# Moving the sliding-window pooling to GpSimd with its own scratch, an earlier release of the norm PSUM bank, and new schedule positions for the rotary stages

A Trainium2 kernel in raw Bass, reviewed for correctness before it was run.

## The reference

~~~python
import math
import jax, jax.numpy as jnp
from jax import lax
import numpy as np
D_MODEL = 2048
BATCH = 1
SEQ = 256
DEPTH = 2
N_META = 16
GRID_W = 64
Q_BLOCK = 128
MIX_WIDTH = D_MODEL
BRANCH_W = MIX_WIDTH // 4
EPS = 1e-6
ROPE_THETA = 500000.0
AXIAL_THETA = 10000.0
A_V_DIM = 128
A_HEADS = BRANCH_W // A_V_DIM
A_QK_DIM = A_V_DIM // 2
A_ROT = A_QK_DIM // 4
B_HEAD_DIM = 128
B_HEADS = BRANCH_W // B_HEAD_DIM
B_KV_HEADS = B_HEADS // 2
C_V_DIM = 128
C_HEADS = BRANCH_W // C_V_DIM
C_NOPE = 128
C_ROPE = 64
C_Q_LORA = 3 * D_MODEL // 16
C_KV_LORA = D_MODEL // 8
POOL_WINDOWS = (2, 4, 8, 16)
D_GROUPS = len(POOL_WINDOWS)
D_GROUP_DIM = BRANCH_W // D_GROUPS
IN_SIZES = (
    A_HEADS * 2 * A_QK_DIM,
    A_HEADS * 2 * A_QK_DIM,
    A_HEADS * A_V_DIM,
    BRANCH_W,
    B_HEADS * B_HEAD_DIM,
    B_KV_HEADS * B_HEAD_DIM,
    B_KV_HEADS * B_HEAD_DIM,
    BRANCH_W,
    C_Q_LORA,
    C_KV_LORA,
    C_ROPE,
    BRANCH_W,
    BRANCH_W,
    BRANCH_W,
)
IN_COLS = sum(IN_SIZES)
kernel_name = 'hybrid_parallel_heads_encoder'
def rms_norm(x, w):
    x32 = x.astype(jnp.float32)
    y = x32 * lax.rsqrt(jnp.mean(x32 * x32, axis=-1, keepdims=True) + EPS)
    return (y * w.astype(jnp.float32)).astype(x.dtype)
def rope_table(pos, dim, theta):
    inv = theta ** (-jnp.arange(0, dim, 2, dtype=jnp.float32) / dim)
    ang = pos.astype(jnp.float32)[:, None] * inv[None, :]
    return jnp.cos(ang), jnp.sin(ang)
def apply_rope(x, cos, sin):
    half = x.shape[-1] // 2
    x1, x2 = x[..., :half], x[..., half:]
    c = cos.astype(x.dtype)
    s = sin.astype(x.dtype)
    return jnp.concatenate([x1 * c - x2 * s, x1 * s + x2 * c], axis=-1)
def softmax32(s, scale):
    return jax.nn.softmax(s.astype(jnp.float32) * scale, axis=-1)
def over_query_blocks(attend, qs):
    meta = tuple(q[:, :N_META] for q in qs)
    def to_blocks(q):
        b, l = q.shape[:2]
        n = (l - N_META) // Q_BLOCK
        return jnp.moveaxis(q[:, N_META:].reshape(b, n, Q_BLOCK, *q.shape[2:]), 1, 0)
    blocks = tuple(to_blocks(q) for q in qs)
    out = lax.map(lambda qb: attend(*qb), blocks)
    out = jnp.moveaxis(out, 0, 1)
    out = out.reshape(out.shape[0], -1, *out.shape[3:])
    return jnp.concatenate([attend(*meta), out], axis=1)
def diff_attention(q_raw, k_raw, v_raw, q_norm_w, k_norm_w, lam_params, subln_w, lambda_init, cos, sin):
    b, l = q_raw.shape[:2]
    q = rms_norm(q_raw.reshape(b, l, A_HEADS, 2, A_QK_DIM), q_norm_w)
    k = rms_norm(k_raw.reshape(b, l, A_HEADS, 2, A_QK_DIM), k_norm_w)
    c, s = cos[:, None, None, :], sin[:, None, None, :]
    q = jnp.concatenate([apply_rope(q[..., :A_ROT], c, s), q[..., A_ROT:]], axis=-1)
    k = jnp.concatenate([apply_rope(k[..., :A_ROT], c, s), k[..., A_ROT:]], axis=-1)
    v = v_raw.reshape(b, l, A_HEADS, A_V_DIM)
    lp = lam_params.astype(jnp.float32)
    lam = jnp.exp(jnp.sum(lp[0] * lp[1])) - jnp.exp(jnp.sum(lp[2] * lp[3])) + lambda_init
    scale = A_QK_DIM ** -0.5
    def attend(qb):
        p = softmax32(jnp.einsum('bqhmd,bkhmd->bhmqk', qb, k), scale)
        w = (p[:, :, 0] - lam * p[:, :, 1]).astype(v.dtype)
        return jnp.einsum('bhqk,bkhd->bqhd', w, v)
    o = over_query_blocks(attend, (q,))
    o = rms_norm(o, subln_w) * (1.0 - lambda_init)
    return o.reshape(b, l, BRANCH_W)
def axial_gqa(q_raw, k_raw, v_raw, q_norm_w, k_norm_w, cos_r, sin_r, cos_c, sin_c):
    b, l = q_raw.shape[:2]
    q = rms_norm(q_raw.reshape(b, l, B_HEADS, B_HEAD_DIM), q_norm_w)
    k = rms_norm(k_raw.reshape(b, l, B_KV_HEADS, B_HEAD_DIM), k_norm_w)
    v = v_raw.reshape(b, l, B_KV_HEADS, B_HEAD_DIM)
    half = B_HEAD_DIM // 2
    def axial(t):
        return jnp.concatenate([
            apply_rope(t[..., :half], cos_r[:, None, :], sin_r[:, None, :]),
            apply_rope(t[..., half:], cos_c[:, None, :], sin_c[:, None, :])], axis=-1)
    q, k = axial(q), axial(k)
    rep = B_HEADS // B_KV_HEADS
    scale = B_HEAD_DIM ** -0.5
    def attend(qb):
        bq, nq = qb.shape[:2]
        qg = qb.reshape(bq, nq, B_KV_HEADS, rep, B_HEAD_DIM)
        p = softmax32(jnp.einsum('bqgrd,bkgd->bgrqk', qg, k), scale).astype(v.dtype)
        return jnp.einsum('bgrqk,bkgd->bqgrd', p, v).reshape(bq, nq, BRANCH_W)
    return over_query_blocks(attend, (q,))
def latent_attention(cq_raw, ckv_raw, kr_raw, q_lat_w, kv_lat_w, w_uq, w_ukv, q_norm_w, k_norm_w, cos, sin):
    b, l = cq_raw.shape[:2]
    c_q = rms_norm(cq_raw, q_lat_w)
    c_kv = rms_norm(ckv_raw, kv_lat_w)
    q = jnp.einsum('blr,rn->bln', c_q, w_uq).reshape(b, l, C_HEADS, C_NOPE + C_ROPE)
    kv = jnp.einsum('blr,rn->bln', c_kv, w_ukv).reshape(b, l, C_HEADS, C_NOPE + C_V_DIM)
    q_nope = rms_norm(q[..., :C_NOPE], q_norm_w[:C_NOPE])
    q_rope = apply_rope(rms_norm(q[..., C_NOPE:], q_norm_w[C_NOPE:]), cos[:, None, :], sin[:, None, :])
    k_nope = rms_norm(kv[..., :C_NOPE], k_norm_w[:C_NOPE])
    v = kv[..., C_NOPE:]
    k_rope = apply_rope(rms_norm(kr_raw, k_norm_w[C_NOPE:]), cos, sin)
    scale = (C_NOPE + C_ROPE) ** -0.5
    def attend(qn, qr):
        s = (jnp.einsum('bqhd,bkhd->bhqk', qn, k_nope).astype(jnp.float32)
             + jnp.einsum('bqhd,bkd->bhqk', qr, k_rope).astype(jnp.float32))
        p = softmax32(s, scale).astype(v.dtype)
        return jnp.einsum('bhqk,bkhd->bqhd', p, v).reshape(qn.shape[0], qn.shape[1], BRANCH_W)
    return over_query_blocks(attend, (q_nope, q_rope))
def multiscale_pool(u, w_group, scale):
    b, l, _ = u.shape
    u32 = u.astype(jnp.float32)
    cs = jnp.concatenate([jnp.zeros((b, 1, BRANCH_W), jnp.float32), lax.cumsum(u32, axis=1)], axis=1)
    t = jnp.arange(l)
    outs = []
    for g, w in enumerate(POOL_WINDOWS):
        lo = jnp.clip(t - w // 2, 0, l)
        hi = jnp.clip(t + w - w // 2, 0, l)
        sl = slice(g * D_GROUP_DIM, (g + 1) * D_GROUP_DIM)
        csg = cs[..., sl]
        cnt = (hi - lo).astype(jnp.float32)[None, :, None]
        mean = (jnp.take(csg, hi, axis=1) - jnp.take(csg, lo, axis=1)) / cnt
        outs.append(mean - u32[..., sl])
    pooled = jnp.stack(outs, axis=2).astype(u.dtype)
    mixed = jnp.einsum('blgc,gcd->blgd', pooled, w_group).reshape(b, l, BRANCH_W)
    return mixed * scale
def hybrid_layer(x, norm_w, w_in, w_out, a_q_norm, a_k_norm, a_lambda, a_subln, b_q_norm, b_k_norm,
                 c_q_lat_norm, c_kv_lat_norm, c_w_uq, c_w_ukv, c_q_norm, c_k_norm, d_w_group, d_scale,
                 lambda_init, tabs):
    cos_a, sin_a, cos_r, sin_r, cos_c, sin_c, cos_m, sin_m = tabs
    h = rms_norm(x, norm_w)
    proj = jnp.einsum('bld,dn->bln', h, w_in)
    split_points = [int(v) for v in np.cumsum(IN_SIZES)[:-1]]
    (aq, ak, av, ag, bq, bk, bv, bg, cq, ckv, ckr, cg, du, dg) = jnp.split(proj, split_points, axis=-1)
    ya = diff_attention(aq, ak, av, a_q_norm, a_k_norm, a_lambda, a_subln, lambda_init, cos_a, sin_a)
    yb = axial_gqa(bq, bk, bv, b_q_norm, b_k_norm, cos_r, sin_r, cos_c, sin_c)
    yc = latent_attention(cq, ckv, ckr, c_q_lat_norm, c_kv_lat_norm, c_w_uq, c_w_ukv, c_q_norm, c_k_norm, cos_m, sin_m)
    yd = multiscale_pool(du, d_w_group, d_scale)
    y = jnp.concatenate([ya * jax.nn.silu(ag), yb * jax.nn.silu(bg),
                         yc * jax.nn.silu(cg), yd * jax.nn.silu(dg)], axis=-1)
    return x + jnp.einsum('bln,nd->bld', y, w_out)
def setup_inputs(seed: int = 0) -> dict:
    key = jax.random.key(seed)
    ks = jax.random.split(key, 24)
    f32 = jnp.float32
    def nrm(k, shape, scale):
        return jax.random.normal(k, shape, f32) * scale
    def gain(k, shape):
        return 1.0 + 0.02 * jax.random.normal(k, shape, f32)
    return {
        'x': nrm(ks[0], (BATCH, SEQ, D_MODEL), 1.0),
        'meta_tokens': nrm(ks[1], (N_META, D_MODEL), 1.0),
        'norm_w': gain(ks[2], (DEPTH, D_MODEL)),
        'w_in': nrm(ks[3], (DEPTH, D_MODEL, IN_COLS), D_MODEL ** -0.5),
        'w_out': nrm(ks[4], (DEPTH, MIX_WIDTH, D_MODEL), MIX_WIDTH ** -0.5),
        'a_q_norm': gain(ks[5], (DEPTH, A_QK_DIM)),
        'a_k_norm': gain(ks[6], (DEPTH, A_QK_DIM)),
        'a_lambda': nrm(ks[7], (DEPTH, 4, A_QK_DIM), 0.1),
        'a_subln': gain(ks[8], (DEPTH, A_V_DIM)),
        'b_q_norm': gain(ks[9], (DEPTH, B_HEAD_DIM)),
        'b_k_norm': gain(ks[10], (DEPTH, B_HEAD_DIM)),
        'c_q_lat_norm': gain(ks[11], (DEPTH, C_Q_LORA)),
        'c_kv_lat_norm': gain(ks[12], (DEPTH, C_KV_LORA)),
        'c_w_uq': nrm(ks[13], (DEPTH, C_Q_LORA, C_HEADS * (C_NOPE + C_ROPE)), C_Q_LORA ** -0.5),
        'c_w_ukv': nrm(ks[14], (DEPTH, C_KV_LORA, C_HEADS * (C_NOPE + C_V_DIM)), C_KV_LORA ** -0.5),
        'c_q_norm': gain(ks[15], (DEPTH, C_NOPE + C_ROPE)),
        'c_k_norm': gain(ks[16], (DEPTH, C_NOPE + C_ROPE)),
        'd_w_group': nrm(ks[17], (DEPTH, D_GROUPS, D_GROUP_DIM, D_GROUP_DIM), D_GROUP_DIM ** -0.5),
        'd_scale': gain(ks[18], (DEPTH, BRANCH_W)),
    }
def reference(x, meta_tokens, norm_w, w_in, w_out, a_q_norm, a_k_norm, a_lambda, a_subln, b_q_norm, b_k_norm,
              c_q_lat_norm, c_kv_lat_norm, c_w_uq, c_w_ukv, c_q_norm, c_k_norm, d_w_group, d_scale):
    b, n_tok, d = x.shape
    rows = n_tok // GRID_W
    l = N_META + n_tok
    h = jnp.concatenate([jnp.broadcast_to(meta_tokens[None].astype(x.dtype), (b, N_META, d)), x], axis=1)
    pos = jnp.arange(l, dtype=jnp.int32)
    cos_a, sin_a = rope_table(pos, A_ROT, ROPE_THETA)
    cos_m, sin_m = rope_table(pos, C_ROPE, ROPE_THETA)
    row_pos = jnp.concatenate([jnp.full((N_META,), -1, jnp.int32),
                               jnp.repeat(jnp.arange(rows, dtype=jnp.int32), GRID_W)])
    col_pos = jnp.concatenate([jnp.arange(N_META, dtype=jnp.int32),
                               jnp.tile(jnp.arange(GRID_W, dtype=jnp.int32), rows)])
    cos_r, sin_r = rope_table(row_pos, B_HEAD_DIM // 2, AXIAL_THETA)
    cos_c, sin_c = rope_table(col_pos, B_HEAD_DIM // 2, AXIAL_THETA)
    tabs = (cos_a, sin_a, cos_r, sin_r, cos_c, sin_c, cos_m, sin_m)
    for i in range(DEPTH):
        lambda_init = 0.8 - 0.6 * math.exp(-0.3 * i)
        h = hybrid_layer(h, norm_w[i], w_in[i], w_out[i], a_q_norm[i], a_k_norm[i], a_lambda[i], a_subln[i],
                         b_q_norm[i], b_k_norm[i], c_q_lat_norm[i], c_kv_lat_norm[i], c_w_uq[i], c_w_ukv[i],
                         c_q_norm[i], c_k_norm[i], d_w_group[i], d_scale[i], lambda_init, tabs)
    return h[:, N_META:]
_drawn_inputs = setup_inputs
def setup_inputs(seed=0):
    import zlib
    import numpy as np
    out = dict(_drawn_inputs(seed))
    spreads = {}
    factors = {'norm_w': 3.504,
     'a_q_norm': 8.0,
     'a_k_norm': 8.0,
     'a_subln': 30.103,
     'b_q_norm': 8.0,
     'b_k_norm': 8.0,
     'c_q_lat_norm': 8.0,
     'c_kv_lat_norm': 8.0,
     'c_q_norm': 8.0,
     'c_k_norm': 8.0,
     'd_scale': 8.0}
    for name, (base, spread) in spreads.items():
        noise = np.random.default_rng([zlib.crc32(name.encode()), seed]).standard_normal(out[name].shape)
        drawn = base * np.exp(spread * noise) if base else spread * noise
        out[name] = __import__('jax').numpy.asarray(drawn.astype(out[name].dtype))
    for name, factor in factors.items():
        out[name] = (out[name] * factor).astype(out[name].dtype)
    return out
~~~

## The kernel before

This version passed the check below.

Parts that the change does not touch are left out, as marked.

~~~python
import math
from contextlib import ExitStack
import numpy as np
from concourse import mybir
D_MODEL, SEQ, DEPTH, N_META, GRID_W = 2048, 256, 2, 16, 64
L = N_META + SEQ
EPS = 1e-6
KT = D_MODEL // 128
CK = 4
CHUNK = CK * 256
N_PAIRS = 23
O_PAIRS = D_MODEL // 256
U_CHUNKS = 5
LEAD_PAIRS = 4
SLOTS = 4 * N_PAIRS + U_CHUNKS + 4 * O_PAIRS
ENTRIES = (SLOTS + 1) // 2
RAW, RING, AHEAD = 3, 4, 3
WARM = 5
K_BLOCKS = [(0, 128), (128, 128), (256, L - 256)]
OFF = dict(aq=0, ak=512, av=1024, ag=1536, bq=2048, bk=2560, bv=2816, bg=3072, cq=3584, ckv=3968,
           ckr=4224, cg=4288, du=4800, dg=5312)
PAIRS = [("cq", 0), ("ckv", 0), ("cqr", 2), ("cg", 0), ("cg", 2), ("du", 0), ("du", 2),
         ("aq", 0), ("ak", 0), ("av", 0), ("ag", 0), ("aq", 2), ("ak", 2), ("av", 2), ("ag", 2),
         ("bk", 0), ("bv", 0), ("bq", 0), ("bg", 0), ("bq", 2), ("bg", 2), ("dg", 0), ("dg", 2)]
PC = dict(norm=0, aq=16, ak=17, sub=18, bq=19, bk=21, cq=23, ckv=26, qn=28, qr=30, kn=31, kr=33, dsc=34)
N_PAR = 38
B_HEAD_AT = (0, 2, 1, 3)
PAIRED = ("bq", "bk", "qn", "kn")
N_MATS = 3 * 128
CC = dict(ident=0, ones=128, halves=256, edge=N_MATS,
          **{name: N_MATS + 64 + L * i
             for i, name in enumerate(("cos_a", "sin_a", "neg_b", "cos_b", "sin_b", "cos_c", "sin_c"))})
N_CONST = N_MATS + 64 + 7 * L
def lambda_init(layer):
    return 0.8 - 0.6 * math.exp(-0.3 * layer)
UP_TILES = (2, 2, 2, 4, 3)
# ... lines 37 to 46 left out
    return [(q, min(128, L - q)) for q in range(q0, L, 128)]
def summed_with(layer, i):
    tiles = query_tiles(layer)
    if tiles[-1][1] < 128 and i >= len(tiles) - 2:
        return len(tiles) - 2, len(tiles) - 1
    return i, i
OUT_ORDER = (0, 2, 1, 3)
FIRST_STEP = {("c", 0): (5, 3), ("c", 2): (7, 3), ("a", 0): (10, 2), ("a", 1): (12, 1), ("a", 2): (14, 1),
              ("a", 3): (16, 1), ("b", 0): (19, -1), ("b", 2): (21, 0)}
GATE_LATER = {("cg", 0): 5, ("cg", 1): 6, ("cg", 2): 0, ("cg", 3): 2, ("ag", 0): 0, ("ag", 1): 2, ("ag", 2): 2,
              ("ag", 3): 1, ("bg", 0): 0, ("bg", 1): 2, ("bg", 2): 0, ("bg", 3): 1, ("dg", 0): 0, ("dg", 1): 2,
              ("dg", 2): 0, ("dg", 3): 1}
def score_steps(layer):
    n = len(query_tiles(layer))
    first = {key: pair_slot(p) + more for key, (p, more) in FIRST_STEP.items()}
    return [(s0 + 2 * i, b, h, i) for (b, h), s0 in first.items() for i in range(n)]
AT_TENSOR = dict(chunk=0.5, score=0.515, lat_stat=0.595, xsum=0.6, rope_stat=0.6, sub_stat=0.6, mix=0.605, pv=0.61,
                 p_turn=0.863, v_turn=1.817)
AT_SCALAR = dict(rope_fin=-0.166, lat_fin=0.07, mix_out=0.09, lat_pre=0.097, sub_fin=0.1, rope_pre=0.62,
                 y_split=0.66, xscale=0.283, sub_pre=0.439, x_out=0.55, p_out=0.56, gate=0.65, s_exp=0.579,
                 lift=0.6, up_out=0.705, up_next=0.715, split=0.71, x_square=0.72, y_gate=0.73, y_lat=0.74, lam_exp=0.793, v_out=1.297)
AT_VECTOR = dict(sq_sum=0.64, lat_sum=0.2, rope_mid=0.25, s_max=-0.418, lam_dot=-0.35, sub_fin=-0.345, rope_fin=-0.34, lat_fin=0.055, head_out=0.17,
                 y_split=0.75, pool=0.266, xscale=0.283, gate=0.7, s_scale=0.491, x_out=0.512, rescale=0.55,
                 x_add=0.614, split=0.71, lam_out=0.82, y_gate=0.76, y_lat=0.72)
MOVED = {**{("lift", l, 3, 0): -0.55 for l in range(DEPTH)}, **{("split", l, 18): -0.98 for l in range(DEPTH)},
         ("split", 1, 56): 0.54, ("lift", 1, 2, 1): 0.49, ("lift", 0, 22, 0): -0.39, ("split", 1, 102): 0.87,
         ("rescale", 0, 20, 1): 1.01, ("split", 1, 101): 0.95}
def make_plan(at_engine):
    plan = []
    def at(slot, stage):
        kind = {"gate": "y_gate", "lat_fin": "y_lat"}.get(stage[1], "y_split") if stage[0] == "y_split" else stage[0]
        kind = "lat_sum" if stage[:2] == ("sq_sum", "lat") else kind
        if kind in at_engine:
            plan.append((slot + at_engine[kind] + MOVED.get(stage, 0), len(plan), stage))
    for n in (0, 1):
        plan += [(-11, 2 * n, ("split_half", n)), (-11, 2 * n + 1, ("x_half", n))]
    for s in range(1, AHEAD + 1):
        plan.append((-10 + 2 * s, 0, ("split", 0, s)))
    plan += [(-5, 0, ("x_first", 0, 1)), (-3, 0, ("x_first", 0, 2)), (2.9, 0, ("x_first", 0, 3))]
    for g in range(DEPTH * SLOTS):
# ... lines 87 to 89 left out
    for l in range(DEPTH):
        g0 = l * SLOTS
        if l == 0:
            for c in range(4):
                at(c + 5, ("x_square", l, c))
            for n in range(3):
                at(n + 7, ("x_add", l, n))
            for n, stage in enumerate(("lam_dot", "lam_exp", "lam_out")):
                at(10 + n, (stage, l))
        at(g0 + (2 if l else 10), ("xsum", l))
# ... lines 100 to 182 left out
def build(nc, xt, w_stream, params, lam_rows, consts, out):
    F32, F32R = mybir.dt.float32, mybir.dt.float32r
    ALU, ACT, AX = mybir.AluOpType, mybir.ActivationFunctionType, mybir.AxisListType
    ctx = ExitStack()
    def sb(name, shape, dt=F32):
        return ctx.enter_context(nc.sbuf_tensor(name, shape, dt))
    def bank(name):
        return ctx.enter_context(nc.psum_tensor(name, [128, 512], F32))
    def sem(name):
        return ctx.enter_context(nc.semaphore(name))
# ... lines 193 to 195 left out
    x = sb("x", [128, KT, L])
    h_hi = sb("h_hi", [128, KT, L], F32R)
    h_lo = sb("h_lo", [128, KT, L], F32R)
    y_hi = sb("y_hi", [128, KT, L], F32R)
    y_lo = sb("y_lo", [128, KT, L], F32R)
    con = sb("con", [128, N_CONST])
    par = sb("par", [128, DEPTH * N_PAR])
    q_st = sb("q_st", [128, 4, L])
    k_st = sb("k_st", [128, 4, L])
    v_st = sb("v_st", [128, 3, 4 * 128])
    g_st = sb("g_st", [128, 4, L])
    c_st = sb("c_st", [128, 8, L])
    row = sb("row", [128, 2, L + 16])
    sq = sb("sq", [128, 4, L])
    qw = sb("qw", [128, 2, L])
    rn = sb("rn", [128, L])
    tab = sb("tab", [128, 2, L + 16])
    ta, tb = tab[:, 0, :], tab[:, 1, :]
    gate_e = c_st[:, 4, :]
    pooled = sb("pooled", [128, L])
    probs = sb("probs", [128, 2, 2, L])
    p_t = sb("p_t", [128, 2, 3, 144])
    acc = pooled
    rinv = sb("rinv", [128, L])
    d_w = sb("d_w", [128, 4 * 128])
    yt = sb("yt", [128, 2 * 144])
    stat = sb("stat", [128, 8])
    lam_in = v_st[:, 0, 0:DEPTH * 256]
    lam_sum = sb("lam_sum", [128, DEPTH * 2])
    neg_lam = sb("neg_lam", [128, DEPTH])
    sub_w = sb("sub_w", [128, DEPTH])
    eps_c = sb("eps_c", [128, 1])
    one_c = sb("one_c", [128, 1])
    dense = [bank("dense0"), bank("dense1")]
    norm_ps, swap_ps = bank("norm_ps"), bank("swap_ps")
    s_ps = [bank("s_ps0"), bank("s_ps1")]
    t_ps, o_ps = bank("t_ps"), bank("o_ps")
    def const(name, n=L):
        return con[:, CC[name]:CC[name] + n]
    ident, ones, halves = const("ident", 128), const("ones", 128), const("halves", 128)
    def pcol(l, name, i=0):
        c = l * N_PAR + PC[name] + i
        return par[:, c:c + 1]
    LATENT = {"cq": (0, 3), "ckv": (3, 2)}
    SCALE = {"a": 64 ** -0.5, "b": 128 ** -0.5, "c": 192 ** -0.5}
# ... lines 241 to 252 left out
    def pair_view(t, n):
        w = max(n, 128)
        return t[:, 0:2 * w].rearrange("p (m q) -> p m q", m=2)[:, :, 0:n]
    s_const, s_par, s_lam, s_dw = sem("s_const"), sem("s_par"), sem("s_lam"), sem("s_dw")
    s_x = [sem(f"s_x{i}") for i in range(4)]
    s_first = [sem(f"s_first{i}") for i in range(4)]
    s_half, s_x_half = sem("s_half"), sem("s_x_half")
    half_hi, half_lo, warm_zero = sem("half_hi"), sem("half_lo"), sem("warm_zero")
    s_tab = sem("s_tab")
    s_raw = [sem(f"s_raw{i}") for i in range(RAW)]
    s_stored = sem("s_stored")
    hi_ready, lo_ready, chunk_done = sem("hi_ready"), sem("lo_ready"), sem("chunk_done")
    tile_done = sem("tile_done")
    lifted = sem("lifted")
    scaled = sem("scaled")
    up_taken = sem("up_taken")
    xt_taken = sem("xt_taken")
    sq_x = sem("sq_x")
    h_hi_ready, h_ready = sem("h_hi_ready"), sem("h_ready")
    acc_ready = sem("acc_ready")
    pre_done, stat_done, rn_ready, fin_done = sem("pre_done"), sem("stat_done"), sem("rn_ready"), sem("fin_done")
    turned_v, v_ready = sem("turned_v"), sem("v_ready")
    gate_exp, gate_done = sem("gate_exp"), sem("gate_done")
    pooled_ready, mixed_ps, mixed = sem("pooled_ready"), sem("mixed_ps"), sem("mixed")
    scores_ready, bias_ready, exp_done, w_ready = (sem("scores_ready"), sem("bias_ready"),
                                                   sem("exp_done"), sem("w_ready"))
    turned_p, pt_ready, pv_done, o_taken = sem("turned_p"), sem("pt_ready"), sem("pv_done"), sem("o_taken")
    y_hi_done, y_ready = sem("y_hi_done"), sem("y_ready")
    act_own, dve_own = sem("act_own"), sem("dve_own")
    lam_ready, lam_exp = sem("lam_ready"), sem("lam_exp")
    tails_zero = sem("tails_zero")
    summed, rotated = sem("summed"), sem("rotated")
    def up_tiles(c):
        return UP_TILES[c]
    def up_no(c, j):
        return sum(up_tiles(i) for i in range(c)) + j + 1
    def chunk_size(s):
        kind, a, _ = chunk_kind(0, s)
        return 768 if kind == "up" and a < 3 else CHUNK
    def chunk_kind(l, s):
        if l == 0 and s < 8:
            return "in", s % 2, s // 2
        u0 = pair_slot(3) + 4
        if u0 <= s < u0 + U_CHUNKS:
            return "up", s - u0, 0
        if s >= pair_slot(N_PAIRS):
            n = s - pair_slot(N_PAIRS)
            return ("out", n % 2, n // 2) if n < 8 else ("out", *divmod(n, 4))
        return ("in", *divmod(s - (U_CHUNKS if s > u0 else 0), 4))
    u_end = pair_slot(3) + 4 + U_CHUNKS
    def entry(l, s):
# ... lines 304 to 392 left out
    def swap_taken_value(stage):
        if stage[0] == "v_turn":
            return v_no[stage[1:4]]
        return 4 * stage[1] + stage[2] + 1
    def scaled_of(l, kind, i):
        if kind == "kr":
            return n_scaled[(l, "cqr", 2, 1)]
# ... lines 400 to 513 left out
    def _(sp):
# ... lines 515 to 524 left out
        for e in range(2, DEPTH * ENTRIES):
# ... lines 526 to 531 left out
            if e % ENTRIES == 0 and e:
                l = e // ENTRIES
                sp.wait_ge(mixed_ps, 4 * l)
                sp.dma_start(d_w[:, :], consts[:, N_CONST + 512 * l:N_CONST + 512 * l + 512]).then_inc(s_dw, 16)
            sp.dma_start(raw[:, e % RAW, :], w_stream[e, :, :]).then_inc(s_raw[e % RAW], 16)
            if e == 2:
                sp.dma_start(x[:, 12:16, :], xt[:, 12:16, :]).then_inc(s_x[3], 16)
            if e == 5:
                sp.dma_start(lam_in, lam_rows).then_inc(s_lam, 16)
                sp.dma_start(con[:, 0:N_MATS], consts[:, 0:N_MATS]).then_inc(s_const, 16)
            if e == 6:
                sp.dma_start(con[:, N_MATS:N_CONST], consts[:, N_MATS:N_CONST]).then_inc(s_tab, 16)
                sp.dma_start(d_w[:, :], consts[:, N_CONST:N_CONST + 512]).then_inc(s_dw, 16)
        q0 = first_query(DEPTH - 1)
# ... lines 546 to 550 left out
    def _(pe):
# ... lines 552 to 559 left out
        def bank_for(tile):
            if tile in side:
# ... lines 562 to 564 left out
                elif j == 0:
                    pe.wait_ge(rn_ready, 1 + max(n for st, n in norm_order.items() if st[1] == l))
                else:
                    last = [st for st in swap_list if st[1] == l][-1]
# ... lines 569 to 574 left out
        def chunk(l, s):
# ... lines 576 to 578 left out
            if g == 0:
                first_chunk(hi, lo).then_inc(chunk_done, 1)
                return
            pe.wait_ge(lo_ready, g + 1)
# ... lines 583 to 604 left out
            mm.then_inc(chunk_done, 1)
        def first_chunk(hi, lo):
            for k in range(CK):
                if k == 0:
# ... lines 609 to 612 left out
                for j in (0, 1):
                    c = 256 * k + 128 * j
                    mm = three(dense[j][:, 0:L], hi[:, c:c + 128], lo[:, c:c + 128],
                               h_hi[:, k, :], h_lo[:, k, :], k == 0, False)
            return mm
        def up_chunk(l, c, hi, lo):
            if c == 0:
                pe.wait_ge(y_ready, y_count[(l, "cq")])
# ... lines 621 to 623 left out
            for j in range(up_tiles(c)):
                ps = bank_for(tile_no[(l, "up", c, j)])
                if c < 3:
                    for k in range(3):
                        w = slice(256 * k + 128 * j, 256 * k + 128 * j + 128)
                        mm = three(ps[:, 0:L - q0], hi[:, w], lo[:, w],
                                   y_hi[:, k, q0:L], y_lo[:, k, q0:L], k == 0, k == 2)
                elif c == 3:
                    for k in range(2):
                        w = slice(512 * k + 128 * j, 512 * k + 128 * j + 128)
                        mm = three(ps[:, 0:L], hi[:, w], lo[:, w],
                                   y_hi[:, 3 + k, :], y_lo[:, 3 + k, :], k == 0, k == 1)
                else:
                    t, n = K_BLOCKS[j]
                    for k in range(2):
                        w = slice(512 * k, 512 * k + 512)
                        mm = three(ps[0:n, :], y_hi[:, 3 + k, t:t + n], y_lo[:, 3 + k, t:t + n],
                                   hi[:, w], lo[:, w], k == 0, k == 1)
                if j < up_tiles(c) - 1:
                    mm.then_inc(tile_done, 1)
            return mm
        def norm_free(*stage):
            n = norm_order[stage]
            if n:
                pe.wait_ge(rn_ready, n)
        def swap_free(*stage):
            n = swap_order[stage]
            if n:
                prev = swap_list[n - 1]
                pe.wait_ge(takes_swap[prev[0]], swap_taken_value(prev))
        def xsum(l):
            pe.wait_ge(acc_ready, 1 + KT * l)
            pe.wait_ge(s_const, 16)
            norm_free("xsum", l)
            nc.tensor.matmul(norm_ps[:, 0:L], ones, acc[:, :], start=True, stop=True).then_inc(stat_done, 1)
        def rope_stat(l, key, i):
            t0 = rope_from(l, key)
            if key in PAIRED:
                pe.wait_ge(summed, sum_no[("rope", l, key, i)])
            else:
                pe.wait_ge(pre_done, pre_no[("rope_pre", l, key, i)])
            norm_free("rope_stat", l, key, i)
            sums = nc.tensor.matmul(norm_ps[:, t0:L], halves, sq[:, 2 * parity("rope_stat", l, key, i), t0:L],
                                    start=True, stop=True)
            sums.then_inc(stat_done, 1)
        def lat_stat(l, key):
            pe.wait_ge(summed, sum_no[("lat", l, key)])
            norm_free("lat_stat", l, key)
            nc.tensor.matmul(norm_ps[:, 0:L], ones, sq[:, 0 if key == "cq" else 1, :],
                             start=True, stop=True).then_inc(stat_done, 1)
        def v_turn(l, kind, i, j):
            pe.wait_ge(scaled, scaled_of(l, kind, i))
            swap_free("v_turn", l, kind, i, j)
            for b, (t, n) in enumerate(K_BLOCKS):
                mm = nc.tensor.transpose(swap_ps[0:n, 128 * b:128 * b + 128], row[:, j, 8 + t:8 + t + n], ident)
            mm.then_inc(turned_v, 1)
        def mix(l, g):
            pe.wait_ge(pooled_ready, 4 * l + g + 1)
            if g == 0:
                pe.wait_ge(s_dw, 16 * (l + 1))
            swap_free("mix", l, g)
            nc.tensor.matmul(swap_ps[:, 0:L], d_w[:, 128 * g:128 * g + 128], pooled[:, :],
                             start=True, stop=True).then_inc(mixed_ps, 1)
        def score(l, n):
            _, branch, h, i = score_steps(l)[n]
            q, nq = query_tiles(l)[i]
            k = step_no[(l, n)]
            for key, hh in needs_of(branch, h):
                pe.wait_ge(fin_done, fin_no[("rope_fin", l, key, hh)])
            if k:
                pe.wait_ge(exp_done, 2 * k)
# ... lines 695 to 751 left out
    def _(act):
        own = [0]
        def link(ins):
            own[0] += 1
            ins.then_inc(act_own, 1)
            act.wait_ge(act_own, own[0])
        def signal(ins, which, n):
            ins.then_inc(which, 1)
            act.wait_ge(which, n)
        def setup(_):
# ... lines 762 to 808 left out
        def lift(l, p, j):
# ... lines 810 to 816 left out
            else:
                prev = previous_row(l, p)
                if prev:
# ... lines 820 to 823 left out
                    elif pk == "du":
                        act.wait_ge(pooled_ready, 4 * prev[0] + i + 1)
                    elif pk in ("bq", "bk"):
                        act.wait_ge(rotated, mid_no[(prev[0], pk, pi // 2)])
                    elif pk[1] == "g":
                        act.wait_ge(gate_done, gate_no[("gate", prev[0], pk, i, j)])
            signal(nc.scalar.activation(tile_place(l, p, j), ps[:, 0:L - tile_from(l, kind, j)], ACT.Copy), lifted,
                   scaled_no[(l, p, j)])
# ... lines 832 to 848 left out
        def buffers_free(*stage):
# ... lines 850 to 852 left out
            if fins:
                act.wait_ge(fin_done, fins)
        def rope_pre(l, key, i, j):
            branch, width = rope[key]
            t0 = rope_from(l, key)
            if key in ("bq", "bk"):
                for t in (0, 1):
                    act.wait_ge(scaled, scaled_of(l, key, 2 * i + t))
            elif key not in ("qn", "kn", "qr"):
                act.wait_ge(scaled, scaled_of(l, key, i))
            buffers_free("rope_stat", l, key, i)
            half = parity("rope_stat", l, key, i)
            if key in PAIRED:
                signal(nc.scalar.activation(sq[:, 2 * half:2 * half + 2, t0:L], pair_source(key, i)[:, :, t0:L],
                                            ACT.Square), pre_done, pre_no[("rope_pre", l, key, i)])
                return
            src = rope_source(key, i, j)[:, t0:L]
            square = nc.scalar.activation(sq[:, 2 * half, t0:L], src, ACT.Square)
            if branch:
                link(square)
                square = nc.scalar.activation(qw[:, half, t0:L], src, ACT.Copy, scale=pcol(l, key))
            signal(square, pre_done, pre_no[("rope_pre", l, key, i)])
        def lat_pre(l, key):
            k0, n = LATENT[key]
            act.wait_ge(scaled, scaled_no[(l, 2, 0) if key == "cq" else (l, 1, 1)])
            if key == "cq":
                buffers_free("lat_stat", l, key)
            else:
                act.wait_ge(summed, sum_no[("lat", l, "cq")])
            first = 0 if key == "cq" else 1
            signal(nc.scalar.activation(sq[:, first:first + n, :], c_st[:, k0:k0 + n, :], ACT.Square), pre_done,
                   pre_no[("lat_pre", l, key)])
        def sub_pre(l, n):
            t0 = first_query(l)
            act.wait_ge(pv_done, sums_before[step_no[(l, n)] + 1])
            buffers_free("sub_stat", l, n)
            signal(nc.scalar.activation(sq[:, 2 * parity("sub_stat", l, n), t0:L], o_ps[:, t0:L], ACT.Square), pre_done,
                   pre_no[("sub_pre", l, n)])
        def inverse_root(stat_stage, fin_stage, width, t0, out_):
            n = norm_order[stat_stage]
            act.wait_ge(stat_done, n + 1)
            if fins_before[fin_stage]:
                act.wait_ge(fin_done, fins_before[fin_stage])
            link(nc.scalar.activation(rn[:, t0:L], norm_ps[:, t0:L], ACT.Ln, scale=1.0 / width, bias=eps_c[:, 0:1]))
            signal(nc.scalar.activation(out_, rn[:, t0:L], ACT.Exp, scale=-0.5), rn_ready, n + 1)
        def xscale(l):
            if l:
                act.wait_ge(scaled, 2 * N_PAIRS * l)
            inverse_root(("xsum", l), ("xscale", l), D_MODEL, 0, rinv[:, :])
        def rope_fin(l, key, i):
            t0 = rope_from(l, key)
            inverse_root(("rope_stat", l, key, i), ("rope_fin", l, key, i), rope[key][1], t0, rn[:, t0:L])
        def lat_fin(l, key):
            k0, n = LATENT[key]
            inverse_root(("lat_stat", l, key), ("lat_fin", l, key), 128 * n, 0, rn[:, :])
        def sub_fin(l, n):
            t0 = first_query(l)
            inverse_root(("sub_stat", l, n), ("sub_fin", l, n), 128, t0, rn[:, t0:L])
        def y_split(*source):
            n, out_, src, ready = y_tile(*source)
            l = source[1]
            act.wait_ge(*ready)
            if source[0] != "lat_fin":
                act.wait_ge(chunk_done, SLOTS * l + u_end)
            elif l:
                act.wait_ge(chunk_done, SLOTS * l)
            signal(nc.scalar.activation(out_(y_hi), src, ACT.Copy), y_hi_done, n)
        def gate(l, kind, i, j):
            t0 = gate_from(l)
            n = gate_no[("gate", l, kind, i, j)]
            act.wait_ge(scaled, scaled_of(l, kind, i))
            act.wait_ge(y_ready, y_count[(l, "ckv")])
            if n > 1:
                act.wait_ge(gate_done, n - 1)
            e = gate_e[:, t0:L]
            link(nc.scalar.activation(e, row[:, j, 8 + t0:8 + L], ACT.Exp, scale=-1.0))
            link(nc.scalar.activation(e, e, ACT.Ln, bias=one_c[:, 0:1]))
            signal(nc.scalar.activation(e, e, ACT.Exp, scale=-1.0), gate_exp, n)
        def v_out(l, kind, i):
            act.wait_ge(turned_v, v_no[(l, kind, i)])
# ... lines 933 to 938 left out
            signal(nc.scalar.activation(v_st[0:16, 2, c], swap_ps[0:16, 256:384], ACT.Copy), v_ready,
                   v_no[(l, kind, i)])
        def mix_out(l, g):
            n = 4 * l + g + 1
            act.wait_ge(mixed_ps, n)
            act.wait_ge(y_ready, y_count[(l, "ckv")])
            signal(nc.scalar.activation(c_st[:, g, :], swap_ps[:, 0:L], ACT.Copy, scale=pcol(l, "dsc", g)), mixed, n)
# ... lines 946 to 982 left out
    def _(dve):
        own = [0]
        def link(ins):
            own[0] += 1
            ins.then_inc(dve_own, 1)
            dve.wait_ge(dve_own, own[0])
        def signal(ins, which, n):
            ins.then_inc(which, 1)
            dve.wait_ge(which, n)
        def setup(_):
# ... lines 993 to 1013 left out
        def x_add(l, n):
# ... lines 1015 to 1020 left out
            signal(nc.vector.tensor_tensor(acc[:, :], a[:, 0, :], a[:, 1, :], ALU.add), acc_ready, 1)
        def lam_dot(_):
            dve.wait_ge(s_lam, 16)
            for l in range(DEPTH):
# ... lines 1025 to 1071 left out
        def rescale(l, p, j):
            dve.wait_ge(lifted, scaled_no[(l, p, j)])
            out_ = tile_place(l, p, j)
            dve.wait_ge(rn_ready, norm_order[("xsum", l)] + 1)
            signal(nc.vector.tensor_tensor(out_, out_, rinv[:, tile_from(l, PAIRS[p][0], j):L], ALU.mult), scaled,
                   scaled_no[(l, p, j)])
        def sq_sum(what, l, key, i=None):
            n = sum_no[(what, l, key) if i is None else (what, l, key, i)]
            if what == "lat":
                dve.wait_ge(pre_done, pre_no[("lat_pre", l, key)])
                if key == "cq":
                    link(nc.vector.tensor_tensor(sq[:, 1, :], sq[:, 1, :], sq[:, 2, :], ALU.add))
# ... lines 1084 to 1088 left out
            t0, half = rope_from(l, key), parity("rope_stat", l, key, i)
            dve.wait_ge(pre_done, pre_no[("rope_pre", l, key, i)])
            a, b = sq[:, 2 * half, t0:L], sq[:, 2 * half + 1, t0:L]
            signal(nc.vector.tensor_tensor(a, a, b, ALU.add), summed, n)
        def rope_mid(l, key, i):
            t0 = rope_from(l, key)
            n = L - t0
# ... lines 1096 to 1105 left out
        def pair_fin(l, key, i):
            t0 = rope_from(l, key)
            out_ = pair_target(key, i)[:, :, t0:L]
            dve.wait_ge(rn_ready, norm_order[("rope_stat", l, key, i)] + 1)
            if key in ("bq", "bk"):
                last = nc.vector.tensor_tensor(out_, out_, twice(rn[:, t0:L], L - t0), ALU.mult)
# ... lines 1112 to 1117 left out
            signal(last, fin_done, fin_no[("rope_fin", l, key, i)])
        def rope_fin(l, key, i):
            if key in PAIRED:
                pair_fin(l, key, i)
# ... lines 1122 to 1125 left out
            if branch:
                half = parity("rope_stat", l, key, i)
                cos, sin = const("cos_" + branch)[:, t0:L], const("sin_" + branch)[:, t0:L]
                apart = 8 if branch == "a" else 16
                dve.wait_ge(pre_done, pre_no[("rope_pre", l, key, i)])
                link(nc.vector.stream_shuffle(ta[:, t0:L], qw[:, half, t0:L], [d ^ apart for d in range(32)]))
                link(nc.vector.tensor_tensor(ta[:, t0:L], ta[:, t0:L], sin, ALU.mult))
                link(nc.vector.tensor_tensor(tb[:, t0:L], qw[:, half, t0:L], cos, ALU.mult))
                link(nc.vector.tensor_tensor(tb[:, t0:L], tb[:, t0:L], ta[:, t0:L], ALU.add))
                if branch == "a":
                    free = store_free(l, branch, key[-1], i)
                    if free:
                        dve.wait_ge(scores_ready, free)
            dve.wait_ge(rn_ready, norm_order[("rope_stat", l, key, i)] + 1)
            last = nc.vector.tensor_tensor(out_, tb[:, t0:L], rn[:, t0:L], ALU.mult)
            signal(last, fin_done, fin_no[("rope_fin", l, key, i)])
        def y_split(*source):
            n, out_, src, _ = y_tile(*source)
            dve.wait_ge(y_hi_done, n)
            signal(nc.vector.tensor_tensor(out_(y_lo), src, out_(y_hi).bitcast(F32), ALU.subtract), y_ready, n)
        def lat_fin(l, key):
            k0, n = LATENT[key]
            dve.wait_ge(rn_ready, norm_order[("lat_stat", l, key)] + 1)
            for k in range(k0, k0 + n):
                ins = nc.vector.scalar_tensor_tensor(c_st[:, k, :], c_st[:, k, :], pcol(l, key, k - k0), rn[:, :],
                                                     ALU.mult, ALU.mult)
                if k < k0 + n - 1:
                    link(ins)
            signal(ins, fin_done, fin_no[("lat_fin", l, key)])
        def sub_fin(l, n):
            h = score_steps(l)[n][2]
            t0 = first_query(l)
            dve.wait_ge(rn_ready, norm_order[("sub_stat", l, n)] + 1)
            signal(nc.vector.scalar_tensor_tensor(ta[:, t0:L], o_ps[:, t0:L], sub_w[:, l:l + 1], rn[:, t0:L],
                                                  ALU.mult, ALU.mult), o_taken, o_before[step_no[(l, n)]] + 1)
            signal(nc.vector.tensor_tensor(yt[:, t0:L], ta[:, t0:L], g_st[:, h, t0:L], ALU.mult), fin_done,
                   fin_no[("sub_fin", l, n)])
        def head_out(l, n):
            _, b, h, i = score_steps(l)[n]
            q, nq = summed_tile(l, i)
            k = step_no[(l, n)]
            dve.wait_ge(pv_done, sums_before[k + 1])
            signal(nc.vector.tensor_tensor(pair_view(yt, nq), pair_view(o_ps, nq), g_st[:, h:h + 2, q:q + nq],
                                           ALU.mult), o_taken, o_before[k] + 1)
        def gate(l, kind, i, j):
            t0 = gate_from(l)
            n = gate_no[("gate", l, kind, i, j)]
            g = row[:, j, 8 + t0:8 + L]
            e = gate_e[:, t0:L]
            dve.wait_ge(gate_exp, n)
            if kind != "dg":
                signal(nc.vector.tensor_tensor(g_st[:, i, t0:L], g, e, ALU.mult), gate_done, n)
                return
            link(nc.vector.tensor_tensor(ta[:, t0:L], g, e, ALU.mult))
            dve.wait_ge(mixed, 4 * l + i + 1)
            signal(nc.vector.tensor_tensor(c_st[:, i, t0:L], ta[:, t0:L], c_st[:, i, t0:L], ALU.mult), gate_done, n)
        def pool(l, g, j):
            u = row[:, j, :]
            wide = L + 16
            link(nc.vector.tensor_tensor(ta[:, 1:wide], u[:, 0:wide - 1], u[:, 1:wide], ALU.add))
            src, dst, lo, hi, step = ta, tb, 1, wide, 1
            for _ in range(g):
                link(nc.vector.tensor_tensor(dst[:, lo + step:hi - step], src[:, lo:hi - 2 * step],
                                             src[:, lo + 2 * step:hi], ALU.add))
                lo, hi, step = lo + step, hi - step, 2 * step
                src, dst = dst, src
            edge = con[:, CC["edge"] + 16 * g:CC["edge"] + 16 * g + 16]
            link(nc.vector.tensor_tensor(src[:, 8:16], src[:, 8:16], edge[:, 0:8], ALU.mult))
            link(nc.vector.tensor_tensor(src[:, L:L + 8], src[:, L:L + 8], edge[:, 8:16], ALU.mult))
            n = 4 * l + g
            if n:
                dve.wait_ge(mixed_ps, n)
            signal(nc.vector.scalar_tensor_tensor(pooled[:, :], src[:, 8:8 + L], 1.0 / (2 << g), u[:, 8:8 + L],
                                                  ALU.mult, ALU.subtract), pooled_ready, n + 1)
        def s_max(l, n):
            k = step_no[(l, n)]
            _, b, h, i = score_steps(l)[n]
            nq = query_tiles(l)[i][1]
            dve.wait_ge(scores_ready, k + 1)
            for m in (0, 1):
                link(nc.vector.reduce_max(stat[0:nq, m:m + 1], s_ps[m][0:nq, 0:L], AX.X))
            signal(nc.vector.tensor_scalar(stat[0:nq, 2:4], stat[0:nq, 0:2], -SCALE[b], None, ALU.mult),
                   bias_ready, k + 1)
        def s_scale(l, n):
            k = step_no[(l, n)]
            _, b, h, i = score_steps(l)[n]
            nq = query_tiles(l)[i][1]
            dve.wait_ge(exp_done, 2 * k + 2)
            link(nc.vector.reciprocal(stat[0:nq, 6:8], stat[0:nq, 4:6]))
            p = [probs[0:nq, k % 2, m, :] for m in (0, 1)]
            if b == "a":
                link(nc.vector.tensor_tensor(stat[0:nq, 7:8], stat[0:nq, 7:8], neg_lam[0:nq, l:l + 1], ALU.mult))
                link(nc.vector.tensor_scalar(p[1], p[1], stat[0:nq, 7:8], None, ALU.mult))
                last = nc.vector.scalar_tensor_tensor(p[0], p[0], stat[0:nq, 6:7], p[1], ALU.mult, ALU.add)
            else:
                link(nc.vector.tensor_scalar(p[0], p[0], stat[0:nq, 6:7], None, ALU.mult))
                last = nc.vector.tensor_scalar(p[1], p[1], stat[0:nq, 7:8], None, ALU.mult)
            signal(last, w_ready, k + 1)
        run = dict(setup=setup, split_half=split_half, x_half=x_half, x_first=x_first, x_add=x_add, lam_dot=lam_dot, lam_out=lam_out,
                   x_out=x_out, split=split, rescale=rescale, sq_sum=sq_sum, rope_mid=rope_mid, rope_fin=rope_fin,
                   lat_fin=lat_fin, sub_fin=sub_fin, head_out=head_out, y_split=y_split, gate=gate, pool=pool,
                   s_max=s_max, s_scale=s_scale)
        waited = [False]
        for stage, *what in vector_plan:
            if stage in ("rope_mid", "rope_fin") and not waited[0]:
                dve.wait_ge(s_tab, 16)
                waited[0] = True
            if stage in run:
                run[stage](*what)
    ctx.close()
C_TURN = [16 * h + 32 * t + d for h in (0, 1) for t in (0, 1) for d in range(16)]
def constants():
    def table(pos, dim, theta):
        inv = np.float32(theta) ** (-np.arange(0, dim, 2, dtype=np.float32) / np.float32(dim))
        ang = (pos.astype(np.float32)[:, None] * inv[None, :].astype(np.float32)).astype(np.float32)
        c, s = np.cos(ang.astype(np.float64)).T, np.sin(ang.astype(np.float64)).T
        return np.concatenate([c, c]), np.concatenate([-s, s])
    out = np.zeros((128, N_CONST), np.float32)
    def put(name, a):
        out[:, CC[name]:CC[name] + a.shape[1]] = a
    pos = np.arange(L)
    rot = 16
    c, s = table(pos, rot, 500000.0)
    cos_a, sin_a = np.ones((128, L)), np.zeros((128, L))
    for m in (0, 64):
        cos_a[m:m + rot], sin_a[m:m + rot] = c, s
    put("cos_a", cos_a)
    put("sin_a", sin_a)
    rows = np.concatenate([np.full(N_META, -1), np.repeat(np.arange(SEQ // GRID_W), GRID_W)])
    cols = np.concatenate([np.arange(N_META), np.tile(np.arange(GRID_W), SEQ // GRID_W)])
# ... lines 1256 to 1264 left out
    put("ones", np.ones((128, 128)))
    put("halves", (i[:, None] // 64 == i[None, :] // 64).astype(np.float32))
    t = np.concatenate([np.arange(8), np.arange(L - 8, L)])
    for g in range(4):
        w = 2 << g
        n = np.clip(t + w - w // 2, 0, L) - np.clip(t - w // 2, 0, L)
        out[:, CC["edge"] + 16 * g:CC["edge"] + 16 * g + 16] = w / n.astype(np.float64)
    return out
B_HALVES = [list(range(a, a + 32)) + list(range(a + 64, a + 96)) for a in (0, 32)]
def pack_weights(w_in, w_out, uq, ukv):
    stream = np.zeros((DEPTH * ENTRIES, 128, 2, CHUNK), w_in.dtype)
    for l in range(DEPTH):
        wi = w_in[l].reshape(KT, 128, -1)
        wo = w_out[l].reshape(KT, 128, -1)[[0, 1, 2, 3] + [4 + h for h in B_HEAD_AT] + list(range(8, KT))]
        n = l * 2 * ENTRIES
        def add(block):
            nonlocal n
            b = block.transpose(1, 0, 2).reshape(128, -1)
# ... lines 1283 to 1339 left out
def kernel(**inputs):
# ... lines 1341 to 1353 left out
    args = [nc.dram_tensor(f"{n}_dram", a.shape, mybir.dt.from_np(a.dtype), kind="ExternalInput").ap()
            for n, a in arrays.items()]
    out = nc.dram_tensor("out_dram", (128, KT, SEQ), mybir.dt.float32, kind="ExternalOutput").ap()
# ... lines 1357 to 1361 left out
~~~

## The change

The change takes the multiscale pooling chain off VectorE and runs it on GpSimd with private scratch `slide`, so it no longer competes for VectorE's queue with rescale, rope and softmax work. The norm PSUM bank is handed back to TensorE as soon as the Ln activation has read it, through `norm_taken`, instead of after the following Exp. ScalarE's `rope_fin` moves to just after the statistic matmul and VectorE's `rope_mid` moves behind the square sums. Together these should shorten the norm and rope chain without altering the arithmetic.

~~~diff
--- before.py
+++ after.py
@@ -61,12 +61,12 @@
     first = {key: pair_slot(p) + more for key, (p, more) in FIRST_STEP.items()}
     return [(s0 + 2 * i, b, h, i) for (b, h), s0 in first.items() for i in range(n)]
 AT_TENSOR = dict(chunk=0.5, score=0.515, lat_stat=0.595, xsum=0.6, rope_stat=0.6, sub_stat=0.6, mix=0.605, pv=0.61,
                  p_turn=0.863, v_turn=1.817)
-AT_SCALAR = dict(rope_fin=-0.166, lat_fin=0.07, mix_out=0.09, lat_pre=0.097, sub_fin=0.1, rope_pre=0.62,
+AT_SCALAR = dict(rope_fin=-0.39, lat_fin=0.07, mix_out=0.09, lat_pre=0.097, sub_fin=0.1, rope_pre=0.62,
                  y_split=0.66, xscale=0.283, sub_pre=0.439, x_out=0.55, p_out=0.56, gate=0.65, s_exp=0.579,
                  lift=0.6, up_out=0.705, up_next=0.715, split=0.71, x_square=0.72, y_gate=0.73, y_lat=0.74, lam_exp=0.793, v_out=1.297)
-AT_VECTOR = dict(sq_sum=0.64, lat_sum=0.2, rope_mid=0.25, s_max=-0.418, lam_dot=-0.35, sub_fin=-0.345, rope_fin=-0.34, lat_fin=0.055, head_out=0.17,
+AT_VECTOR = dict(sq_sum=0.64, lat_sum=0.2, rope_mid=0.8, s_max=-0.418, lam_dot=-0.35, sub_fin=-0.345, rope_fin=-0.34, lat_fin=0.055, head_out=0.17,
                  y_split=0.75, pool=0.266, xscale=0.283, gate=0.7, s_scale=0.491, x_out=0.512, rescale=0.55,
                  x_add=0.614, split=0.71, lam_out=0.82, y_gate=0.76, y_lat=0.72)
 MOVED = {**{("lift", l, 3, 0): -0.55 for l in range(DEPTH)}, **{("split", l, 18): -0.98 for l in range(DEPTH)},
          ("split", 1, 56): 0.54, ("lift", 1, 2, 1): 0.49, ("lift", 0, 22, 0): -0.39, ("split", 1, 102): 0.87,
@@ -210,8 +210,9 @@
     qw = sb("qw", [128, 2, L])
     rn = sb("rn", [128, L])
     tab = sb("tab", [128, 2, L + 16])
     ta, tb = tab[:, 0, :], tab[:, 1, :]
+    slide = sb("slide", [128, 2, L + 16])
     gate_e = c_st[:, 4, :]
     pooled = sb("pooled", [128, L])
     probs = sb("probs", [128, 2, 2, L])
     p_t = sb("p_t", [128, 2, 3, 144])
@@ -281,8 +282,9 @@
     act_own, dve_own = sem("act_own"), sem("dve_own")
     lam_ready, lam_exp = sem("lam_ready"), sem("lam_exp")
     tails_zero = sem("tails_zero")
     summed, rotated = sem("summed"), sem("rotated")
+    norm_taken, gp_own = sem("norm_taken"), sem("gp_own")
     def up_tiles(c):
         return UP_TILES[c]
     def up_no(c, j):
         return sum(up_tiles(i) for i in range(c)) + j + 1
@@ -644,9 +646,9 @@
             return mm
         def norm_free(*stage):
             n = norm_order[stage]
             if n:
-                pe.wait_ge(rn_ready, n)
+                pe.wait_ge(norm_taken, n)
         def swap_free(*stage):
             n = swap_order[stage]
             if n:
                 prev = swap_list[n - 1]
@@ -892,9 +894,10 @@
             n = norm_order[stat_stage]
             act.wait_ge(stat_done, n + 1)
             if fins_before[fin_stage]:
                 act.wait_ge(fin_done, fins_before[fin_stage])
-            link(nc.scalar.activation(rn[:, t0:L], norm_ps[:, t0:L], ACT.Ln, scale=1.0 / width, bias=eps_c[:, 0:1]))
+            signal(nc.scalar.activation(rn[:, t0:L], norm_ps[:, t0:L], ACT.Ln, scale=1.0 / width, bias=eps_c[:, 0:1]),
+                   norm_taken, n + 1)
             signal(nc.scalar.activation(out_, rn[:, t0:L], ACT.Exp, scale=-0.5), rn_ready, n + 1)
         def xscale(l):
             if l:
                 act.wait_ge(scaled, 2 * N_PAIRS * l)
@@ -1178,26 +1181,8 @@
                 return
             link(nc.vector.tensor_tensor(ta[:, t0:L], g, e, ALU.mult))
             dve.wait_ge(mixed, 4 * l + i + 1)
             signal(nc.vector.tensor_tensor(c_st[:, i, t0:L], ta[:, t0:L], c_st[:, i, t0:L], ALU.mult), gate_done, n)
-        def pool(l, g, j):
-            u = row[:, j, :]
-            wide = L + 16
-            link(nc.vector.tensor_tensor(ta[:, 1:wide], u[:, 0:wide - 1], u[:, 1:wide], ALU.add))
-            src, dst, lo, hi, step = ta, tb, 1, wide, 1
-            for _ in range(g):
-                link(nc.vector.tensor_tensor(dst[:, lo + step:hi - step], src[:, lo:hi - 2 * step],
-                                             src[:, lo + 2 * step:hi], ALU.add))
-                lo, hi, step = lo + step, hi - step, 2 * step
-                src, dst = dst, src
-            edge = con[:, CC["edge"] + 16 * g:CC["edge"] + 16 * g + 16]
-            link(nc.vector.tensor_tensor(src[:, 8:16], src[:, 8:16], edge[:, 0:8], ALU.mult))
-            link(nc.vector.tensor_tensor(src[:, L:L + 8], src[:, L:L + 8], edge[:, 8:16], ALU.mult))
-            n = 4 * l + g
-            if n:
-                dve.wait_ge(mixed_ps, n)
-            signal(nc.vector.scalar_tensor_tensor(pooled[:, :], src[:, 8:8 + L], 1.0 / (2 << g), u[:, 8:8 + L],
-                                                  ALU.mult, ALU.subtract), pooled_ready, n + 1)
         def s_max(l, n):
             k = step_no[(l, n)]
             _, b, h, i = score_steps(l)[n]
             nq = query_tiles(l)[i][1]
@@ -1222,17 +1207,48 @@
                 last = nc.vector.tensor_scalar(p[1], p[1], stat[0:nq, 7:8], None, ALU.mult)
             signal(last, w_ready, k + 1)
         run = dict(setup=setup, split_half=split_half, x_half=x_half, x_first=x_first, x_add=x_add, lam_dot=lam_dot, lam_out=lam_out,
                    x_out=x_out, split=split, rescale=rescale, sq_sum=sq_sum, rope_mid=rope_mid, rope_fin=rope_fin,
-                   lat_fin=lat_fin, sub_fin=sub_fin, head_out=head_out, y_split=y_split, gate=gate, pool=pool,
+                   lat_fin=lat_fin, sub_fin=sub_fin, head_out=head_out, y_split=y_split, gate=gate,
                    s_max=s_max, s_scale=s_scale)
         waited = [False]
         for stage, *what in vector_plan:
             if stage in ("rope_mid", "rope_fin") and not waited[0]:
                 dve.wait_ge(s_tab, 16)
                 waited[0] = True
             if stage in run:
                 run[stage](*what)
+    @block.gpsimd
+    def _(gp):
+        own = [0]
+        def link(ins):
+            own[0] += 1
+            ins.then_inc(gp_own, 1)
+            gp.wait_ge(gp_own, own[0])
+        def pool(l, g, j):
+            u = row[:, j, :]
+            pa, pb = slide[:, 0, :], slide[:, 1, :]
+            wide = L + 16
+            gp.wait_ge(scaled, scaled_of(l, "du", g))
+            link(nc.gpsimd.tensor_tensor(pa[:, 1:wide], u[:, 0:wide - 1], u[:, 1:wide], ALU.add))
+            src, dst, lo, hi, step = pa, pb, 1, wide, 1
+            for _ in range(g):
+                link(nc.gpsimd.tensor_tensor(dst[:, lo + step:hi - step], src[:, lo:hi - 2 * step],
+                                             src[:, lo + 2 * step:hi], ALU.add))
+                lo, hi, step = lo + step, hi - step, 2 * step
+                src, dst = dst, src
+            edge = con[:, CC["edge"] + 16 * g:CC["edge"] + 16 * g + 16]
+            link(nc.gpsimd.tensor_tensor(src[:, 8:16], src[:, 8:16], edge[:, 0:8], ALU.mult))
+            link(nc.gpsimd.tensor_tensor(src[:, L:L + 8], src[:, L:L + 8], edge[:, 8:16], ALU.mult))
+            n = 4 * l + g
+            if n:
+                gp.wait_ge(mixed_ps, n)
+            link(nc.gpsimd.tensor_scalar(src[:, 8:8 + L], src[:, 8:8 + L], 1.0 / (2 << g), None, ALU.mult))
+            nc.gpsimd.tensor_tensor(pooled[:, :], src[:, 8:8 + L], u[:, 8:8 + L], ALU.subtract).then_inc(pooled_ready, 1)
+        gp.wait_ge(s_tab, 16)
+        for stage, *what in vector_plan:
+            if stage == "pool":
+                pool(*what)
     ctx.close()
 C_TURN = [16 * h + 32 * t + d for h in (0, 1) for t in (0, 1) for d in range(16)]
 def constants():
     def table(pos, dim, theta):
~~~

## The check

The check is the build for the chip, then a run in the instruction-level simulator with its race detector on. The run must end, and the outputs must be finite and agree with the reference within bounds. The ways it can end:

A. it passes
B. a data race: two accesses to the same memory (SBUF, PSUM or DRAM) that nothing orders, a PSUM bank conflict among them
C. a semaphore race: a wait that different increments can meet, or an increment or clear that is not ordered with a wait and can change what the wait sees
D. deadlock or hang: instructions wait on each other for ever, whether the build finds the cycle, the simulator stops, or the run times out
E. NaN or inf turns up in an output or on the way
F. wrong values: finite, but they differ from the reference by more than the check allows
G. a read of memory that was never written or still holds another tile's data, or an access out of bounds
H. the build refuses the kernel: no space, an operand or instruction that the hardware rules do not allow, or a check of the builder such as low-precision accumulation
I. the chip stops the program with an error

## The review, before the run

**Pool input.** `row[:, j]` is lifted by ScalarE, rescaled in place by VectorE and now read by GpSimd. `gp.wait_ge(scaled, scaled_of(l, "du", g))` orders the read after the rescale. The old pool had no wait for the zero tails, so VectorE was already ordered after them. The `scaled` wait should carry that over. Reuse of the row is held by `act.wait_ge(pooled_ready, 4 * prev[0] + i + 1)`. The increment sits on the last instruction that reads `u`, and every earlier one is linked. Safe.

**`pooled`, which is also `acc`.**
- For l=0, g=0 there is no `mixed_ps` wait. However, `scaled` follows `rn_ready` of xsum, which follows `stat_done`, so the PE read of `acc` is finished.
- For n≥1, `gp.wait_ge(mixed_ps, n)` protects the previous mix.
- The later `x_out` writes to `acc` come after output matmuls, which depend on `mixed`. Safe.

**Counts.** `pooled_ready` gets one increment per pool, eight in all, matching `4*l+g+1` on PE. `gp_own` is private to GpSimd. `norm_taken` gets one increment per `inverse_root`, with n+1 in the same order as `rn_ready`. Each semaphore has one incrementing engine.

**Norm bank.** Only the Ln reads `norm_ps` in this path, and the Exp works on `rn`. Waiting for `norm_taken >= n` therefore suffices before the next statistic matmul. `rn` is still protected by `fins_before` and `fin_done`. The visible side-bank wait keeps the stronger `rn_ready`.

**Scratch `slide`.** All pool instructions but the last are linked. The last only has `.then_inc(pooled_ready, 1)`, with no wait on GpSimd.
- With g=0, `src` is `pa`. The first instruction of pool g=1 then writes `pa[:, 1:wide]`, and the `scaled` wait does not cover the earlier read.
- This is a write after a read on one engine, on the same partitions. The Trainium skill's GPSIMD Engine Reference says each Q7 core finishes its share of an instruction before starting the next, so the same core cannot overtake itself.
- From g=1 to g=2 the last source is `pb` and the first write is `pa`. From g=2 to g=3 the pair is `pa` and `pa` again.
- Whether the detector accepts this same-engine order is the main race question. Every VectorE and ScalarE instruction shown here is followed by a wait.

**Indices.** For g=3 the valid range is [8, 281), and 8:280 is used. The edges 8:16 and 272:280 lie inside it. `edge` lies after `N_MATS`, covered by `s_tab`. No unwritten column of `slide` is read.

**Numerics and legality.** The scale 1/(2<<g) is a power of two, so splitting the fused multiply-subtract changes no rounding. The operations are fp32 elementwise in SBUF, with no PSUM operand on GpSimd.

**Space.** `slide` costs 2·288·4 = 2304 bytes per partition. The visible tensors plus assumed raw and split rings come to about 203 KiB before and 205 KiB after. The Trainium skill's SBUF page gives about 208 KiB usable. Tight, but it fits.

**Order of stages.** This is the second doubtful place, because the slot numbers are not shown.
- ScalarE `rope_fin` at F−0.39 falls just after a `rope_stat` at F−1+0.6. Its order against `lat_fin` (0.07), `sub_fin` (0.1) and `xscale` (0.283) is unchanged.
- It now precedes same-slot `up_out` (0.705). If a statistic shares a slot with an up chunk that waits mid-chunk for that evacuation, the queues would form a cycle.
- `rope_mid` at 0.8 must stay before VectorE `rope_fin` at F−0.34. That holds if it shares the slot of `sq_sum` (0.64) and the finish is two slots later. The branch-b score positions agree with such a spacing.

The place that deserves least trust is the unwaited final GpSimd instruction against reuse of `pa`, followed by the new stage positions. Neither suspicion is fully closed by the code shown, but both have a plausible safe reading.

A 0.57, B 0.19, C 0.02, D 0.11, E 0.01, F 0.05, G 0.02, H 0.02, I 0.01

Forecast: A

## The result

The version failed with a data race.

~~~text
RaceCondition: Single-core race (core 0)
WRITE(slide) without proper synchronization with prior op READ(slide) which is Pool instruction #10, but this WRITE is only synchronized with Pool instructions through #9.
Prior Instruction I-14070 :  PL TensorTensor wait:S[gp_own]>=4 out=[dt.float32@pooled_set:[[272, 128], [1, 272]]] in=[dt.float32@slide_set+8:[[576, 128], [1, 272]], dt.float32@row_set+8:[[576, 128], [1, 272]]] op=AluOpType.subtract  update:S[pooled_ready]++1
Current Instruction I-14072 :  PL TensorTensor wait:S[scaled]>=12 out=[dt.float32@slide_set+1:[[576, 128], [1, 287]]] in=[dt.float32@row_set+288:[[576, 128], [1, 287]], dt.float32@row_set+289:[[576, 128], [1, 287]]] op=AluOpType.add  update:S[gp_own]++1
~~~

## The repair

A later version passed the same check. Against the failing version:

~~~diff
--- before.py
+++ after.py
@@ -1238,18 +1238,19 @@
                 src, dst = dst, src
             edge = con[:, CC["edge"] + 16 * g:CC["edge"] + 16 * g + 16]
             link(nc.gpsimd.tensor_tensor(src[:, 8:16], src[:, 8:16], edge[:, 0:8], ALU.mult))
             link(nc.gpsimd.tensor_tensor(src[:, L:L + 8], src[:, L:L + 8], edge[:, 8:16], ALU.mult))
             n = 4 * l + g
             if n:
                 gp.wait_ge(mixed_ps, n)
             link(nc.gpsimd.tensor_scalar(src[:, 8:8 + L], src[:, 8:8 + L], 1.0 / (2 << g), None, ALU.mult))
             nc.gpsimd.tensor_tensor(pooled[:, :], src[:, 8:8 + L], u[:, 8:8 + L], ALU.subtract).then_inc(pooled_ready, 1)
+            gp.wait_ge(pooled_ready, n + 1)
         gp.wait_ge(s_tab, 16)
         for stage, *what in vector_plan:
             if stage == "pool":
                 pool(*what)
     ctx.close()
 C_TURN = [16 * h + 32 * t + d for h in (0, 1) for t in (0, 1) for d in range(16)]
 def constants():
     def table(pos, dim, theta):
         inv = np.float32(theta) ** (-np.arange(0, dim, 2, dtype=np.float32) / np.float32(dim))
~~~

## Why

**The lines.** The GpSimd `pool` ends with `nc.gpsimd.tensor_tensor(pooled[:, :], src[:, 8:8 + L], u[:, 8:8 + L], ALU.subtract).then_inc(pooled_ready, 1)`. It raises a semaphore, but nothing on GpSimd waits for it. The removed VectorE version ended in `signal(...)`, which increments `pooled_ready` and then waits for `n + 1`. The move replaced `signal` with a bare increment.

**The order of events.** With g=0 the loop `for _ in range(g)` does not run, so `src` stays `pa`. The trip makes four linked instructions: the add, two edge multiplies and the `tensor_scalar`. That takes `gp_own` to 4, and the subtract follows. The prior instruction in the message matches: it carries `S[gp_own]>=4` and reads `slide_set+8`, which is `pa[:, 8:8 + L]`. Only the layer-0, g=0 trip reaches the subtract with `gp_own` at 4.

The next trip is g=1, with row j=1. The message shows this as inputs at `row_set+288` and `+289`, since one row is 288 wide. Its first add writes `pa[:, 1:wide]`, printed as `slide_set+1` with 287 elements. That add waits only on `S[scaled]>=12`, which VectorE's rescale raises and which says nothing of GpSimd's subtract. The write of `pa` is thus unordered with the read of `pa`.

There is an order through TensorE, but it comes too late. `gp.wait_ge(mixed_ps, n)` implies that the earlier mix ran, and the mix waits on `pooled_ready`. That wait stands after the first add, the widening adds and the edge multiplies of the same trip.

**Other trips.** By the swaps, the last source is `pa` for g=0 and g=2 and `pb` for g=1 and g=3. On the lines shown, the same pair arises again from g=2 to g=3, because row j=1's reuse there waits for the g=1 pool only, and at both places in layer 1. The tool stopped at the first pair, so those are read from the code and not run.

**The repair.** The one added line, `gp.wait_ge(pooled_ready, n + 1)`, makes GpSimd wait for its own subtract before the next trip begins. Only the subtract increments `pooled_ready`, once per trip with n = 4*l + g, so the value names exactly that completion. This is a real ordering, not a silenced check, and it covers every trip.

All the other edits of the change stay as they were in the version that passed. These are `norm_taken`, the private `slide`, `rope_fin=-0.39`, `rope_mid=0.8`, and the multiply split from the subtract. The passing run therefore shows that, with the wait in place, none of them had to change, which also answers the stage-order suspicion and the space estimate.

**Not settled.** How the tool numbers Pool instructions is not shown. "Through #9" fits the `tensor_scalar` whose completion the subtract had waited for.

## On a chip

Probably only the checker objects, though no chip run is shown. The Trainium skill's GPSIMD Engine Reference says each core serves its own 16 partitions and starts the next Pool instruction when it has finished its share of the last; the read and the overwrite here touch the same partitions, so the cross-core staleness measured there does not apply. The page does not measure this overwrite-after-read, so harm is not strictly excluded.

## The review in hindsight

The review found the exact pair of instructions and named `pa` from g=0 to g=1, but chose A with B at 0.19. The step that misled is "so the same core cannot overtake itself". It agrees with the GPSIMD page as a statement about the chip's cores, but the check is a race detector that asks for a semaphore. The review then left "Whether the detector accepts this same-engine order" open and took the favourable reading.

The code leaned the other way. `pool` itself links every other GpSimd instruction through `gp_own`, and the deleted VectorE line used `signal`, which waits after its increment. The review's own remark, "Every VectorE and ScalarE instruction shown here is followed by a wait", was evidence that same-engine order has to be spelt out. The single exception, on reused scratch, was the fault.

The review also passed over the fact that `mixed_ps` does order the two trips, but only after the first write to `pa`. The deadlock suspicion at 0.11 was cleared by the repaired run, which keeps the new stage positions.

## What to carry to other kernels

When work moves to another engine, compare the last instruction of the old and new chain: an increment without a wait on the same engine can leave the next trip's first write to the scratch unordered. This race detector does not take program order on GpSimd as order between a read and a later write of the same bytes. Check where in the trip each wait stands, since a wait that does imply completion is useless to the writes before it. An argument from how the hardware behaves does not close a question about what the checker accepts.
